# A change to a kernel

A Trainium2 kernel in raw Bass. Each change is traced through the code before it is run; then its result is given, and at the end why.

## The inputs

From the reference program:

~~~python
D_MODEL = 1024
BATCH = 1
SEQ = 512
DEPTH = 1
CHUNK = 64
Q_BLOCK = 128
SB_HEADS = 8
SB_HEAD_DIM = 64
SB_WIDTH = SB_HEADS * SB_HEAD_DIM
RET_HEADS = 4
RET_KEY_DIM = 128
RET_VALUE_DIM = 128
RET_QK_WIDTH = RET_HEADS * RET_KEY_DIM
RET_V_WIDTH = RET_HEADS * RET_VALUE_DIM
D_FF = 4 * D_MODEL
RMS_EPS = 1e-6
GN_EPS = 1e-5
ROPE_BASE = 10000.0
SPLIT_SIZES = (SB_WIDTH, SB_WIDTH, SB_WIDTH,
               RET_QK_WIDTH, RET_QK_WIDTH, RET_V_WIDTH, RET_V_WIDTH,
               D_MODEL, D_MODEL)
SPLIT_POINTS = tuple(int(p) for p in np.cumsum(SPLIT_SIZES)[:-1])
W_IN_COLS = int(sum(SPLIT_SIZES))
kernel_name = "sandwich_macaron_stickbreak_retention_hybrid"
_drawn_inputs = setup_inputs
def setup_inputs(seed: int = 0) -> dict:
    key = jax.random.key(seed)
    ks = jax.random.split(key, 20)
    def dense(k, fan_in, fan_out):
        return jax.random.normal(k, (DEPTH, fan_in, fan_out), jnp.float32) * fan_in ** -0.5
    def gain(k):
        return 1.0 + 0.02 * jax.random.normal(k, (DEPTH, D_MODEL), jnp.float32)
    return {
        "x": jax.random.normal(ks[0], (BATCH, SEQ, D_MODEL), jnp.float32),
        "g_ffn1_pre": gain(ks[1]),
        "g_ffn1_post": gain(ks[2]),
        "w_ffn1_gate": dense(ks[3], D_MODEL, D_FF),
        "w_ffn1_up": dense(ks[4], D_MODEL, D_FF),
        "w_ffn1_down": dense(ks[5], D_FF, D_MODEL),
        "g_mix_pre": gain(ks[6]),
        "w_in": dense(ks[7], D_MODEL, W_IN_COLS),
        "w_proj_sb": dense(ks[8], SB_WIDTH, D_MODEL),
        "w_proj_ret": dense(ks[9], RET_V_WIDTH, D_MODEL),
        "w_out": dense(ks[10], D_MODEL, D_MODEL),
        "g_mix_post": gain(ks[11]),
        "g_ffn2_pre": gain(ks[12]),
        "g_ffn2_post": gain(ks[13]),
        "w_ffn2_gate": dense(ks[14], D_MODEL, D_FF),
        "w_ffn2_up": dense(ks[15], D_MODEL, D_FF),
        "w_ffn2_down": dense(ks[16], D_FF, D_MODEL),
    }
def setup_inputs(seed=0):
    import zlib
    import numpy as np
    out = dict(_drawn_inputs(seed))
    spreads = {}
    factors = {'g_ffn1_pre': 2.904,
     'g_ffn1_post': 4.391,
     'g_mix_post': 11.022,
     'g_ffn2_pre': 19.849,
     'g_ffn2_post': 33.831}
    for name, (base, spread) in spreads.items():
        noise = np.random.default_rng([zlib.crc32(name.encode()), seed]).standard_normal(out[name].shape)
        drawn = base * np.exp(spread * noise) if base else spread * noise
        out[name] = __import__('jax').numpy.asarray(drawn.astype(out[name].dtype))
    for name, factor in factors.items():
        out[name] = (out[name] * factor).astype(out[name].dtype)
    return out
~~~

## The kernel

This version passes the check below. Parts that the changes do not touch are left out, as marked.

~~~python
from contextlib import ExitStack
import numpy as np
import concourse.bass as bass
from concourse import mybir
ALU = mybir.AluOpType
ACT = mybir.ActivationFunctionType
F32 = mybir.dt.float32
F32R = mybir.dt.float32r
P = 128
T = 512
D = 1024
KD = D // P
TT = T // P
FF = 4096
NF = FF // P
SBH, SBD = 8, 64
RH, RD = 4, 128
PAIRS = SBH * SBD // P
RMS_EPS, GN_EPS = 1e-6, 1e-5
ARENA = 212832
UNIT = KD * P
SLOTS = 4
AHEAD = 2
HALF = T // 2
KH = KD // 2
PRODUCTS = 7
NG = NF // 2
PE_ORDER = (1, 2, 6, 7, 5, 4, 3)
SPLIT_ORDER = (1, 2, 7, 6, 5, 4, 3)
# ... lines 30 to 33 left out
PLACE = {7: 0, 5: 1, 4: 2, 3: 3, 1: 4, 2: 5, 6: 6}
RAW11, RAW21, RAW12, RAW22 = range(4)
FIRST_SPLITS = ((RAW11, 0, UNIT), (RAW21, 0, UNIT // 2), (RAW21, UNIT // 2, UNIT // 2), (RAW12, 0, UNIT // 2),
                (RAW12, UNIT // 2, UNIT // 2), (RAW22, 0, UNIT // 2), (RAW22, UNIT // 2, UNIT // 2))
FIRST_FREE = {1: 5, 2: 5, 6: 6, 3: 7}
def made(p, m):
# ... lines 40 to 57 stand in the diff
CONST_BYTES = 2080
LINE = 2048
GAP = 512
UP_OFF = 64
ENTRY_OFF = 32
# ... lines 63 to 75 left out
    half = RD // 2
# ... lines 77 to 86 left out
def schedule_heads():
# ... lines 88 to 97 left out
        step, half = n // 2, n % 2
# ... lines 99 to 107 left out
            group += [("split", tile) for tile in steps[step]]
# ... lines 109 to 118 left out
    lead, last = 2 * KD + 4, per_pair * PAIRS - 6
    need = (len(FILLS) - 1) * KD
    events, at = fill[:lead], lead
# ... lines 122 to 130 left out
        at = upto
# ... lines 132 to 146 left out
def build(nc, x, gains, w_gate1, w_up1, w_down1, w_in, w_proj_sb, w_proj_ret, w_out,
          w_gate2, w_up2, w_down2, const, decay_t, rope_t, x_mid, out):
    with ExitStack() as ctx:
        base = -(-nc.sbuf_base // 32) * 32
        ctx.enter_context(nc.sbuf_tensor("arena", [P, ARENA // 4], F32))
        top = [0]
        def place(name, shape, dt=F32, at=None):
            size = -(-int(np.prod(shape[1:])) * 4 // 32) * 32
            off = top[0] if at is None else at
            if at is None:
                top[0] += size
            assert off + size <= ARENA, (name, off + size)
            return nc.alloc_sbuf_tensor_at(name, shape, dt, offset=base + off), off + size
# ... lines 160 to 166 left out
        x_tok, _ = place("x_tok", [P, TT, D])
        h_at = top[0]
        h_hi, _ = place("h_hi", [P, KD, T], F32R)
        h_lo, _ = place("h_lo", [P, KD, T], F32R)
        w_raw, _ = place("w_raw", [P, SLOTS, UNIT])
        w_hi, w_lo, u_hi, u_lo, w_sum = [], [], [], [], []
# ... lines 173 to 183 left out
        act_at = raster + 2 * PRODUCTS * UNIT * 4 + GAP
# ... lines 185 to 188 left out
        s4, _ = place("s4", [P, KH, HALF], at=e)
# ... lines 190 to 194 left out
        s1, _ = place("s1", [P, KH, HALF], at=e)
        s1_lo, e = place("s1_lo", [P, KH, HALF], F32R, at=e)
        s2_hi, e = place("s2_hi", [P, KH, HALF], F32R, at=e)
        s2, _ = place("s2", [P, KH, HALF], at=e)
        s2_lo, e = place("s2_lo", [P, KH, HALF], F32R, at=e)
        s3_hi, e = place("s3_hi", [P, KH, HALF], F32R, at=ea)
        s3, _ = place("s3", [P, KH, HALF], at=e)
        s3_lo, e = place("s3_lo", [P, KH, HALF], F32R, at=e)
        a1, e1 = place("a1", [P, KD, HALF], at=e)
        m7_c, _ = place("m7_c", [P, T], at=e)
# ... lines 205 to 213 left out
        for i in range(LEFT):
            l_hi.append(place(f"l_hi{i}", [P, CHUNKS, HALF], F32R, at=e)[0])
            l_lo.append(place(f"l_lo{i}", [P, CHUNKS, HALF], F32R, at=e + UNIT * 4)[0])
            e += 2 * UNIT * 4
        assert e <= act_at
# ... lines 219 to 221 left out
        xn_m, e = place("xn_m", [P, 2, D], at=e)
        assert e <= small_at
        g_m, e = place("g_m", [P, 2, D], at=act_at + 2 * NG * HALF * 4)
        junk_m, e = place("junk_m", [P, D], at=e)
# ... lines 226 to 233 stand in the diff
        assert e <= ea
        decay, e = place("decay", [P, RH, T], at=mix_at)
        rope, e = place("rope", [P, 2, T], at=e)
        region = e
        assert region % GAP == 0
        en = region + 6 * D * 4
# ... lines 240 to 257 left out
        oe = (small_at - 4 * PAIRS * T * 4) // GAP * GAP
        assert e3 <= oe, (e3, oe)
        o_sb_hi, e4 = place("o_sb_hi", [P, PAIRS, T], F32R, at=oe)
        o_sb_lo, e4 = place("o_sb_lo", [P, PAIRS, T], F32R, at=e4)
# ... lines 262 to 273 stand in the diff
        raw_full = [sem(f"raw_full{i}") for i in range(SLOTS)]
        w_hi_done, w_lo_done, unit_done = sem("w_hi_done"), sem("w_lo_done"), sem("unit_done")
        ident_in, const_in, tables_in = sem("ident_in"), sem("const_in"), sem("tables_in")
        x_in = [sem(f"x_in{t}") for t in range(TT)]
        g_in = [sem(f"g_in{i}") for i in range(6)]
        y_ready, y_squared, y_std, y_rstd, y_scaled, x_done = (
            sem("y_ready"), sem("y_squared"), sem("y_std"), sem("y_rstd"), sem("y_scaled"), sem("x_done"))
        x_squared, x_std, x_rstd, xn_done, xt_done, h_hi_done, h_lo_done = (
            sem("x_squared"), sem("x_std"), sem("x_rstd"), sem("xn_done"), sem("xt_done"), sem("h_hi_done"),
            sem("h_lo_done"))
        silu_done, a_done = sem("silu_done"), sem("a_done")
        f_sum, l_hi_done, l_lo_done = sem("f_sum"), sem("l_hi_done"), sem("l_lo_done")
# ... lines 286 to 300 left out
        z_ready, l_step, sp_raw, sp_ready, cum_done, s_done = (
            sem("z_ready"), sem("l_step"), sem("sp_raw"), sem("sp_ready"), sem("cum_done"), sem("s_done"))
        w_raw_done, w_masked, w_ret, o_done = sem("w_raw_done"), sem("w_masked"), sem("w_ret"), sem("o_done")
        osb_hi_done, osb_lo_done = sem("osb_hi_done"), sem("osb_lo_done")
        v_summed, v_centred = sem("v_summed"), sem("v_centred")
        x_spilled, x_early, x_back, tri_done = sem("x_spilled"), sem("x_early"), sem("x_back"), sem("tri_done")
        sp_hi_done, sp_lo_done, cum_hi_done, cum_lo_done = (
            sem("sp_hi_done"), sem("sp_lo_done"), sem("cum_hi_done"), sem("cum_lo_done"))
        gn_copied, gn_squared, gn_var, gn_std = (
            sem("gn_copied"), sem("gn_squared"), sem("gn_var"), sem("gn_std"))
        gate_abs, gate_exp, gate_ln, gate_log, gate_scaled, gate_made = (
            sem("gate_abs"), sem("gate_exp"), sem("gate_ln"), sem("gate_log"), sem("gate_scaled"), sem("gate_made"))
# ... lines 313 to 318 stand in the diff
                return
            eng.wait_ge(s, value)
        def cum_count(i):
            return 6 * (i // 8) + min(i % 8 + 1, 6) if i >= 0 else 0
        def c(col, n=P):
            return cst[:, col:col + n]
        events = schedule_heads()
        score_tiles = [e[1] for e in events if e[0] == "z"]
        sb_tiles = [t for t in score_tiles if t[1] < 2]
        ret_tiles = [t for t in score_tiles if t[1] == 2]
# ... lines 329 to 331 left out
        O_SB, O_RET, FILL = 4, 5, 6
        GATE_BANK = (6, 7)
        G_PRE1, G_POST1, G_PRE_MIX, G_POST_MIX, G_PRE2, G_POST2 = range(6)
# ... lines 335 to 338 left out
        LAST = SLOTS
        def merge_bank(par, j):
            return ((6, 7, 0, 1), (2, 3, 4, 5))[par][j]
        def v_slot(j):
            return j + 1 if j in (4, 5) else j % SLOTS
# ... lines 344 to 350 stand in the diff
            return slice(t * P, (t + 1) * P)
        def tile_bank(n, t, dh):
            return (6 + dh, 5 * dh)[t - 2] if n == 0 and t >= 2 else 2 * t + dh
        def block_of(n, t, dh):
            return ps[:, tile_bank(n, t, dh), :].rearrange("p (k c) -> p k c", c=P)
        def channels_of(half):
            return slice(half * KH, (half + 1) * KH)
        def pair_cols(tile):
            return tile[:, :].rearrange("p (f t) -> p f t", f=2)
        def bank_cols(bank):
            return ps[:, bank, :].rearrange("p (f t) -> p f t", f=2)
# ... lines 362 to 372 left out
        def bank_two(first):
            return ps[:, first:first + 3:2, :]
        N_T = 4 * (NG - 1)
        T_ORDER = (7, 6, 4, 5)
        N_SUMS = 3 * (NG - 1)
        FIRST_AT = {RAW11: (u_hi[PLACE[1]], u_lo[PLACE[1]]), RAW21: (u_hi[PLACE[2]], u_lo[PLACE[2]]),
                    RAW12: (u_hi[PLACE[6]], u_lo[PLACE[6]]), RAW22: (b22_hi, b22_lo)}
        def split_tiles(p, m):
            return (b22_hi, b22_lo) if isinstance(p, int) and p == 1 and m == 3 else (u_hi[PLACE[m]], u_lo[PLACE[m]])
        block = ctx.enter_context(nc.Block())
# ... lines 383 to 389 stand in the diff
                return w.rearrange("(k p) c -> p k c", p=P)[:, :, bass.ts(f, P)]
            def rows(w, f):
                return w[bass.ts(f, P), :].rearrange("p (k c) -> p k c", k=KD)
            def gain(i):
                sp_eng.dma_start(G_TILE[i], gains[i].unsqueeze(0).broadcast_to([P, D])).then_inc(g_in[i], 16)
            def ffn_loads(fi, u0, wg, wu, wd, x_src):
                ud = u0 + PRODUCTS * NG
                def block(slot, p):
                    w = wg if slot in (RAW11, RAW21) else wu
# ... lines 399 to 480 left out
            for c0 in (C_VSB, C_VR):
                for j in range(4):
                    src = w_in[2 * j * P:(2 * j + 2) * P, c0 * P:c0 * P + T].rearrange("(k p) c -> p k c", p=P)
                    load(u, u % SLOTS, src)
                    u += 1
            sp_eng.wait_ge(unit_done, U_V)
            sp_eng.dma_start(decay[:, :, :], decay_t).then_inc(tables_in, 16)
            for t in range(TT):
                sp_eng.wait_ge(x_done, t + 1)
                sp_eng.dma_start(x_mid[tok(t), :], x_tok[:, t, :]).then_inc(x_spilled, 16)
            sp_eng.wait_ge(unit_done, U_V + 6)
            sp_eng.dma_start(rope[:, :, :], rope_t).then_inc(tables_in, 16)
# ... lines 493 to 514 stand in the diff
                sp_eng.dma_start(out[tok(t), :], x_tok[:, t, :]).then_inc(out_stored, 16)
            for half in range(2):
                sp_eng.wait_ge(x_done, 3 * TT + half)
                cs = slice(half * T, (half + 1) * T)
                sp_eng.dma_start(out[tok(TT - 1), cs], x_tok[:, TT - 1, cs]).then_inc(out_stored, 16)
            sp_eng.wait_ge(out_stored, 16 * (TT + 1))
        @block.tensor
        def _(pe):
            def evacuated(f):
                kind, p = FILLS[f]
                if kind in ("q", "k"):
                    pe.wait_ge(q_lo_done, 2 * p + "qk".index(kind) + 1)
# ... lines 527 to 542 left out
            def row_product(bank, s_hi, s_lo, slot, col, first, last):
                wh, wl = w_hi[slot][:, col:col + T], w_lo[slot][:, col:col + T]
                pe.matmul(ps[:, bank, :], s_hi, wh, start=first, stop=False)
                pe.matmul(ps[:, bank, :], s_hi, wl, start=False, stop=False)
                return pe.matmul(ps[:, bank, :], s_lo, wh, start=False, stop=last)
            def unit(u, slot, bank, hi, lo, nk=KD):
                pe.wait_ge(w_lo_done, u + 1)
                for k in range(nk):
                    last = product(bank, (slot, k * P), hi[:, k, :], lo[:, k, :], k == 0, k == nk - 1)
                last.then_inc(unit_done, 1)
# ... lines 553 to 567 left out
            def first_gate_head():
                pe.wait_ge(lo_first, 2)
                wh, wl = FIRST_AT[RAW11]
                for part in range(2):
# ... lines 572 to 575 left out
                    for f in range(2):
                        o = ps[:, B_GATE[0][0], f * HALF:(f + 1) * HALF]
                        for k in (2 * part, 2 * part + 1):
                            cols = slice((2 * k + f) * P, (2 * k + f + 1) * P)
# ... lines 580 to 585 left out
            def blocks(bank, weights, hi, lo, first, last):
                for f in range(2):
                    o = ps[:, bank, f * HALF:(f + 1) * HALF]
                    for k in range(KH):
                        col = (2 * k + f) * P
                        wh, wl = weights[0][:, col:col + P], weights[1][:, col:col + P]
                        pe.matmul(o, wl, hi[:, k, :], start=first and f == 0 and k == 0, stop=False,
                                  skip_group_check=True)
                        pe.matmul(o, wh, hi[:, k, :], start=False, stop=False, skip_group_check=True)
                        mm = pe.matmul(o, wh, lo[:, k, :], start=False, stop=last and k == KH - 1,
                                       skip_group_check=True)
                return mm
# ... lines 598 to 780 left out
            for ev in events:
# ... lines 782 to 840 left out
                elif ev[0] == "o":
# ... lines 842 to 855 left out
                    pe.matmul(o, vv, wt[:, no % 4, 0:W], start=(b == TT - 1), stop=True,
                              skip_group_check=True).then_inc(o_done, 1)
                    no += 1
                elif ev[0] == "gate":
                    j, k = ev[1], ev[2]
                    if k == 0:
                        pe.wait_ge(w_lo_done, U_MERGE + j + 1)
                        evacuated(len(FILLS) - 2 + j)
                    mm = product(GATE_BANK[j], (j, k * P), h_hi[:, k, :], h_lo[:, k, :], k == 0, k == KD - 1)
                    if k == KD - 1:
                        mm.then_inc(unit_done, 1)
                elif ev[0] == "gn_d":
                    pe.wait_ge(gn_copied, ev[1] + 1)
# ... lines 869 to 903 stand in the diff
                mm.then_inc(unit_done, 1)
            def last_out(t, halves=(0, 1)):
                if halves == (0, 1):
                    for k in range(KD - LAST, KD):
                        if t == 0:
                            pe.wait_ge(w_lo_done, U_OUT + k + 1)
                            pe.wait_ge(m_lo_done, k + 1)
                        for dh in halves:
                            mm = out_part(k, t, dh)
# ... lines 913 to 934 left out
        def _(act_eng):
            act_eng.dma_start(cst[:, 0:MEAN], const[:, 0:MEAN]).then_inc(ident_in, 16)
            act_eng.preload_act_table_set("sqrt_and_others")
            def split(u, slot, turn, cols=UNIT):
                act_eng.wait_ge(raw_full[slot], turn * 16 + 16)
                wait(act_eng, unit_done, u - (SLOTS - 1))
                act_eng.activation(w_hi[slot][:, 0:cols], w_raw[:, slot, 0:cols], ACT.Copy).then_inc(w_hi_done, 1)
            def split_u(u):
                if u < U_END:
                    split(u, u % SLOTS, raw_turn(u), unit_cols(u))
            def y_spread(n, t, last_unit=None):
# ... lines 946 to 956 left out
                first = n != 1 and t >= 2
                cs = slice(T if first else 0, D)
# ... lines 959 to 1232 left out
            for ev in chain_first(events):
# ... lines 1234 to 1301 left out
                elif ev[0] == "gn_e":
                    p = ev[1]
                    gate = gn_l[:, p, :]
# ... lines 1305 to 1310 left out
                    act_eng.activation(gate, gate, ACT.Exp, scale=-1.0).then_inc(gate_exp, 1)
                    act_eng.wait_ge(gate_exp, p + 1)
                    act_eng.activation(gate, gate, ACT.Ln, bias=1.0).then_inc(gate_ln, 1)
                elif ev[0] == "gn_g":
                    p = ev[1]
                    act_eng.wait_ge(gate_scaled, p + 1)
                    act_eng.activation(gn_t[:, :], gn_t[:, :], ACT.Exp).then_inc(gate_made, 1)
                elif ev[0] == "gn_f":
# ... lines 1319 to 1343 stand in the diff
            for i in range(PRODUCTS):
                first_hi(1, U_UP2, i)
            last2 = U_OUT + KD - 1
            y_spread(1, 0, last2)
# ... lines 1348 to 1364 left out
        def _(dve):
            def split(u, slot, cols=UNIT):
                dve.wait_ge(w_hi_done, u + 1)
                dve.tensor_tensor(w_lo[slot][:, 0:cols], w_raw[:, slot, 0:cols],
                                  w_hi[slot][:, 0:cols].bitcast(F32), ALU.subtract).then_inc(w_lo_done, 1)
            def split_u(u):
                if u < U_END:
                    split(u, u % SLOTS, unit_cols(u))
# ... lines 1373 to 1381 left out
            def into_stream(n, t, g, gain_half, halves=1):
# ... lines 1383 to 1389 left out
                for i in range(halves):
                    cs = slice(i * w, (i + 1) * w)
# ... lines 1392 to 1743 left out
            for ev in chain_first(events):
# ... lines 1745 to 1748 left out
                if ev[0] == "mm" and ev[2] == KD - 1:
# ... lines 1750 to 1762 left out
                    elif kind in ("qr", "kr"):
# ... lines 1764 to 1767 left out
                        lo, hi = slice(0, RD // 2), slice(RD // 2, RD)
# ... lines 1769 to 1812 left out
                elif ev[0] == "gn_e":
                    p = ev[1]
                    gate = gn_l[:, p, :]
# ... lines 1816 to 1822 left out
                    dve.scalar_tensor_tensor(out=gn_t[:, :], in0=gn_t[:, :], scalar=-0.5, in1=gate, op0=ALU.mult,
                                             op1=ALU.add).then_inc(gate_scaled, 1)
                elif ev[0] == "gn_g":
                    p = ev[1]
                    dve.wait_ge(gn_v, 2 * p + 1)
                    dve.wait_ge(gate_made, p + 1)
                    dve.tensor_tensor(gn_t[:, :], gn_c[:, :], gn_t[:, :], ALU.mult).then_inc(gn_v, 1)
                elif ev[0] == "gn_f":
                    p = ev[1]
# ... lines 1832 to 1860 stand in the diff
                first_lo(U_UP2, i)
            dve.wait_ge(g_in[G_POST_MIX], 16)
            dve.wait_ge(x_back, 32 + 16 * TT)
            into_stream(1, 0, G_POST_MIX, 1.0)
            dve.wait_ge(g_in[G_PRE2], 16)
            normalise(2, 0, G_PRE2)
            into_stream(1, 1, G_POST_MIX, 1.0)
            normalise(2, 1, G_PRE2)
            into_stream(1, 2, G_POST_MIX, 1.0)
# ... lines 1870 to 1883 left out
        def _(pool):
            def weight_sums(fi, ud, wd):
                for step, (j, d) in enumerate(((1, 1), (0, 0), (1, 0))):
                    for q in range(DOWN_UNITS):
# ... lines 1888 to 1893 left out
                        src = wd.rearrange("(g j p) c -> p g j c", j=2, p=P)[:, 2 * q:2 * q + 2, j, d * T:(d + 1) * T]
# ... lines 1895 to 1898 left out
            for ev in events:
                if ev[0] == "z" and ev[1][1] == 0:
# ... lines 1901 to 1906 left out
                    for hh in range(2 if b > 0 else 0):
                        pool.wait_ge(sp_ready, nl + hh + 1)
                        wait(pool, cum_lo_done, cum_count(nl + hh - 2))
                        first = cum[:, hh, (b - 1) * P:b * P]
                        if b == TT - 1:
                            pool.tensor_copy(first, sp[:, hh, 0:P]).then_inc(cum_done, 1)
                        else:
                            pool.tensor_copy(first, sp[:, hh, 0:P])
                            pool.tensor_tensor(cum[:, hh, b * P:T - P], cum[:, hh, b * P:T - P],
                                               sp[:, hh, P:T - b * P], ALU.add).then_inc(cum_done, 1)
                    nl += 2
                elif ev[0] == "s":
                    zi = score_tiles.index(ev[1])
                    pool.wait_ge(w_raw_done, nw + 1)
                    pool.affine_select(out=wt[:, zi % 4, 0:P], in_=wt[:, zi % 4, 0:P], pattern=[[1, P]],
# ... lines 1922 to 1927 stand in the diff
_GAINS = ("g_ffn1_pre", "g_ffn1_post", "g_mix_pre", "g_mix_post", "g_ffn2_pre", "g_ffn2_post")
def kernel(**inputs):
    import concourse.bacc as bacc
    from concourse.bass_utils import run_bass_kernel_spmd
# ... lines 1932 to 1947 left out
~~~

## The check

Each version is built for the chip and then run in the instruction-level simulator with its race detector on. The run must end, and the outputs must be finite and agree with the reference within bounds. A version can fail by a data race, a semaphore race, a deadlock, NaN or inf, wrong values, a read of memory that it has not written, or a refusal by the build. The simulator fills memory that was never written with NaN and refuses most reads of bytes that still belong to an earlier tile.

## Change 1, to the kernel above

~~~diff
--- before.py
+++ after.py
@@ -40,18 +40,23 @@
     return p * PRODUCTS + PE_ORDER.index(m) + 1
 def splits(p, m):
     return p * PRODUCTS + SPLIT_ORDER.index(m) + 1
+PLAIN = 2
+GATE_PAIRS = (KD - PLAIN) // 2
 U_UP1 = 0
 U_DOWN1 = U_UP1 + PRODUCTS * NG
 U_V = U_DOWN1 + PRODUCTS * DOWN_UNITS
 U_HEADS = U_V + 8
 U_MERGE = U_HEADS + 5 * PAIRS
-U_OUT = U_MERGE + 4 * KD
+U_GATES = U_MERGE + 4 * PLAIN
+U_PROJ = U_GATES + -(-PRODUCTS * GATE_PAIRS // SLOTS) * SLOTS
+GATES_END = U_PROJ - U_GATES - PRODUCTS * GATE_PAIRS + 1
+U_OUT = U_PROJ + 2 * (KD - PLAIN)
 U_UP2 = U_OUT + KD
 U_DOWN2 = U_UP2 + PRODUCTS * NG
 U_END = U_DOWN2 + PRODUCTS * DOWN_UNITS
 def raw_turn(u):
     return (u // SLOTS - (PRODUCTS - SLOTS) * NG // SLOTS * ((u >= U_DOWN1) + (u >= U_DOWN2))
-            - 9 * ((u >= U_V) + (u >= U_END)))
+            - 9 * ((u >= U_V) + (u >= U_END)) - ((U_PROJ - U_GATES) // SLOTS - GATE_PAIRS) * (u >= U_PROJ))
 C_QSB, C_KSB, C_VSB, C_QR, C_KR, C_VR, C_GR, C_GATE_SB, C_GATE_RET = 0, 4, 8, 12, 16, 20, 24, 28, 36
 IDENT, EPS, MEAN, NEG_TRI, NEG_ONES = 0, 128, 130, 258, 386
 CONST_COLS = 514
@@ -226,8 +231,8 @@
         quarter = NG * HALF * 4
         g_f, e = place("g_f", [P, 2, D], at=act_at + 4096 - GAP)
         b22_hi, e = place("b22_hi", [P, UNIT], F32R, at=e + ENTRY_OFF)
-        a21_hi, e = place("a21_hi", [P, KH, HALF], F32R, at=act_at + quarter + 4096)
-        b22_lo, e = place("b22_lo", [P, UNIT], F32R, at=act_at + quarter + 12288 - GAP + ENTRY_OFF)
+        b22_lo, e = place("b22_lo", [P, UNIT], F32R, at=act_at + quarter + 2048 + ENTRY_OFF)
+        a21_hi, e = place("a21_hi", [P, KH, HALF], F32R, at=-(-e // GAP) * GAP)
         a21_lo, e = place("a21_lo", [P, KH, HALF], F32R, at=act_at + 2 * quarter + 4096)
         xn_f, e = place("xn_f", [P, 2, D], at=act_at + 3 * quarter + 4096)
         junk_f, e = place("junk_f", [P, D], at=e)
@@ -262,12 +267,26 @@
         o_r_hi, e4 = place("o_r_hi", [P, RH, T], F32R, at=e4)
         gn_l, _ = place("gn_l", [P, RH, T], at=e4)
         o_r_lo, e4 = place("o_r_lo", [P, RH, T], F32R, at=e4)
-        sig, e6 = place("sig", [P, 4, T], at=region)
-        tm, e6 = place("tm", [P, 2, 2, T], at=e6)
-        assert e6 <= en - GAP
-        m_hi, e5 = place("m_hi", [P, KD, T], F32R, at=en - GAP)
-        m_lo, e5 = place("m_lo", [P, KD, T], F32R, at=e5)
-        assert e5 <= oe, (e5, oe)
+        h_sum, e6 = {}, act_at
+        for m in (6, 7, 5, 3):
+            hi, e6 = place(f"h_sum_hi{m}", [P, KH, HALF], F32R, at=e6)
+            whole, _ = place(f"h_sum{m}", [P, KH, HALF], at=e6)
+            lo, e6 = place(f"h_sum_lo{m}", [P, KH, HALF], F32R, at=e6)
+            h_sum[m] = (hi, lo, whole)
+        sigs = []
+        for i in range(2 * GATE_PAIRS - 1):
+            tile, e6 = place(f"sig{i}", [P, 2, T], at=e6)
+            sigs.append(tile)
+        assert e6 <= oe, (e6, oe)
+        sig_last, e6 = place("sig_last", [P, 2, T], at=0)
+        sigs.append(sig_last)
+        tm_plain, e6 = place("tm_plain", [P, 2, T], at=e6)
+        m_plain, e6 = place("m_plain", [P, PLAIN, 2, T], F32R, at=e6)
+        assert e6 <= TT * D * 4
+        h_whole, e6 = place("h_whole", [P, KD, T], at=en + 4 * TT * T * 2)
+        tm, e6 = place("tm", [P, 2, 2, T], at=act_at)
+        m_rest, e6 = place("m_rest", [P, KD - PLAIN, 2, T], F32R, at=act_at + 14848)
+        assert e6 <= oe, (e6, oe)
         ps = ctx.enter_context(nc.psum_tensor("ps", [P, 8, T], F32))
         def sem(name):
             return ctx.enter_context(nc.semaphore(name))
@@ -313,6 +332,9 @@
         gn_v, or_hi_done, or_lo_done = sem("gn_v"), sem("or_hi_done"), sem("or_lo_done")
         sig_done, tm_done, m_done, m_hi_done, m_lo_done = (
             sem("sig_done"), sem("tm_done"), sem("m_done"), sem("m_hi_done"), sem("m_lo_done"))
+        whole_copied, whole_added, mix_comb, mix_s_hi, mix_s_lo = (
+            sem("whole_copied"), sem("whole_added"), sem("mix_comb"), sem("mix_s_hi"), sem("mix_s_lo"))
+        mix_t, mix_copied, mix_summed, mix_sig = sem("mix_t"), sem("mix_copied"), sem("mix_summed"), sem("mix_sig")
         out_stored = sem("out_stored")
         def wait(eng, s, value):
             if isinstance(value, int) and value <= 0:
@@ -344,7 +366,31 @@
         def half_units(stage_unit):
             return UNIT // 2 if stage_unit % 4 >= 2 else UNIT
         def unit_cols(u):
-            return half_units(u - U_MERGE) if U_MERGE <= u < U_OUT else UNIT
+            if U_PROJ <= u < U_OUT:
+                return UNIT // 2
+            return half_units(u - U_MERGE) if U_MERGE <= u < U_GATES else UNIT
+        PROJ_BANK = ((2, 3), (4, 5))
+        MIX_UP, MIX_M2, MIX_DOWN = (6, 1), 7, 0
+        def plain_sig(d, j):
+            return sigs[2 * GATE_PAIRS - 1 - d][:, j, :]
+        def gate_cols(p, branch):
+            return sigs[2 * p + branch]
+        def sig_half(p, branch, half):
+            return gate_cols(p, branch)[:, :, half * HALF:(half + 1) * HALF]
+        def merged(d, part, cs=slice(0, T)):
+            return m_plain[:, d, part, cs] if d < PLAIN else m_rest[:, d - PLAIN, part, cs]
+        def mix_free(eng, p, m):
+            if p:
+                eng.wait_ge(unit_done, U_GATES + PRODUCTS * (p - 1) + PE_ORDER.index(m) + 1)
+            elif m == 1:
+                eng.wait_ge(w_ret, RH * TT)
+            elif m == 2:
+                eng.wait_ge(s_done, len(sb_tiles))
+                eng.wait_ge(w_ret, RH * TT)
+            elif m == 6:
+                eng.wait_ge(o_done, len(score_tiles))
+            else:
+                eng.wait_ge(unit_done, U_GATES - {7: 2, 5: 1, 4: 0, 3: 0}[m])
         def bank_pair(t):
             return ps[:, 2 * t:2 * t + 2, :]
         def tok(t):
@@ -383,7 +429,8 @@
         @block.sync
         def _(sp_eng):
             def load(u, slot, src, cols=UNIT):
-                sp_eng.wait_ge(w_lo_done, u - (SLOTS - 1))
+                if not U_PROJ <= u < U_PROJ + SLOTS - 1:
+                    sp_eng.wait_ge(w_lo_done, u - (SLOTS - 1))
                 dst = w_raw[:, slot, 0:cols].rearrange("p (k c) -> p k c", k=src.shape[1])
                 sp_eng.dma_start(dst, src).then_inc(raw_full[slot], 16)
             def cols(w, f):
@@ -493,22 +540,44 @@
             for kind, p in FILLS:
                 load(u, u % SLOTS, cols(w_in, FILL_COL[kind] + p))
                 u += 1
-            with sp_eng.Fori(0, KD) as d:
+            for d in range(PLAIN):
                 load(d * 4 + U_MERGE, 0, cols(w_in, d + C_GATE_SB))
                 load(d * 4 + U_MERGE + 1, 1, cols(w_in, d + C_GATE_RET))
                 load(d * 4 + U_MERGE + 2, 2, cols(w_proj_sb, d), UNIT // 2)
                 load(d * 4 + U_MERGE + 3, 3, cols(w_proj_ret, d), UNIT // 2)
+                if d == 0:
+                    sp_eng.wait_ge(z_ready, 12 * PAIRS - TT)
+                    for half in range(2):
+                        sp_eng.dma_start(h_whole[:, channels_of(half), :], h_hi[:, channels_of(half), :].bitcast(F32)
+                                         ).then_inc(whole_copied, 16)
+            for p in range(GATE_PAIRS):
+                for slot in (RAW11, RAW12, RAW21, RAW22):
+                    col = ((C_GATE_SB if slot in (RAW11, RAW21) else C_GATE_RET) + PLAIN + 2 * p) * P
+                    k0 = 0 if slot in (RAW11, RAW12) else KH
+                    src = w_in.rearrange("(k p) c -> p k c", p=P)[:, k0:k0 + KH, col:col + 2 * P]
+                    if p == 0:
+                        sp_eng.wait_ge(w_lo_done, U_GATES - SLOTS + slot + 1)
+                    elif slot == RAW22:
+                        sp_eng.wait_ge(w_lo_done, U_GATES + PRODUCTS * p)
+                    else:
+                        sp_eng.wait_ge(mix_t, 4 * p)
+                    sp_eng.dma_start(w_raw[:, slot, :].rearrange("p (k c) -> p k c", k=KH), src
+                                     ).then_inc(raw_full[slot], 16)
+            for i in range(2 * (KD - PLAIN)):
+                d, j = divmod(i, 2)
+                if i < SLOTS - 1:
+                    sp_eng.wait_ge(mix_t, 4 * GATE_PAIRS)
+                load(U_PROJ + i, i % SLOTS, cols((w_proj_sb, w_proj_ret)[j], d + PLAIN), UNIT // 2)
+            for k in range(KD):
+                load(U_OUT + k, k % SLOTS, rows(w_out, k))
             sp_eng.wait_ge(x_spilled, 16 * TT)
-            sp_eng.wait_ge(s_done, len(sb_tiles))
-            sp_eng.wait_ge(gn_v, 2 * PAIRS)
+            sp_eng.wait_ge(m_lo_done, KD)
+            gain(G_POST_MIX)
             for t in range(TT):
+                if t == 2:
+                    gain(G_PRE2)
+                    sp_eng.wait_ge(unit_done, U_OUT + PLAIN)
                 sp_eng.dma_start(x_tok[:, t, :], x_mid[tok(t), :]).then_inc(x_back, 16)
-            for k in range(KD):
-                if k == LAST:
-                    sp_eng.wait_ge(m_lo_done, KD)
-                    gain(G_POST_MIX)
-                    gain(G_PRE2)
-                load(U_OUT + k, k % SLOTS, rows(w_out, k))
             ffn_loads(1, U_UP2, w_gate2, w_up2, w_down2, x_mid)
             for t in range(TT - 1):
                 sp_eng.wait_ge(x_done, 2 * TT + t + 1)
@@ -869,35 +938,86 @@
                     pe.wait_ge(gn_squared, ev[1] + 1)
                     pe.matmul(ps[:, O_RET, :], c(MEAN), gn_t[:, :], start=True, stop=True).then_inc(gn_var, 1)
             pe.wait_ge(osb_lo_done, PAIRS)
-            def merge(d, par, waits, first=0):
+            def plain(d, first=0):
                 for j, (hi, lo, nk) in enumerate(((h_hi, h_lo, KD), (h_hi, h_lo, KD),
                                                   (o_sb_hi, o_sb_lo, PAIRS), (o_r_hi, o_r_lo, RH))):
                     if j < first:
                         continue
-                    if waits and j < 2:
-                        pe.wait_ge(sig_done, d * 2 - 3 + j)
-                    if waits and j >= 2:
-                        pe.wait_ge(tm_done, d * 2 - 5 + j)
-                    if not waits and par == 0 and j == 3:
+                    if d == 0 and j == 3:
                         pe.wait_ge(or_lo_done, RH)
-                    unit(d * 4 + U_MERGE + j, j, merge_bank(par, j), hi, lo, nk)
-            merge(0, 0, False, first=2)
-            merge(1, 1, False)
-            with pe.Fori(1, KD // 2) as turn:
-                d = turn * 2
-                for par in range(2):
-                    merge(d + par, par, True)
+                    unit(d * 4 + U_MERGE + j, j, merge_bank(d, j), hi, lo, nk)
+            plain(0, first=2)
+            plain(1)
+            def half_of(tiles, block):
+                half, k0 = {1: (0, 0), 2: (0, KH), 4: (1, KH)}[block]
+                return tuple(tile[:, k0:k0 + KH, half * HALF:(half + 1) * HALF] for tile in tiles)
+            def gate_product(p, m, bank):
+                stream = h_sum[m][:2] if m in h_sum else half_of((h_hi, h_lo), m)
+                end = GATES_END if p == GATE_PAIRS - 1 and m == PE_ORDER[-1] else 1
+                blocks(bank, (u_hi[PLACE[m]], u_lo[PLACE[m]]), *stream, m in (1, 2, 7), m in (2, 3, 4)
+                       ).then_inc(unit_done, end)
+            def gates(p):
+                n0, bank = U_GATES + PRODUCTS * p, MIX_UP[p % 2]
+                pe.wait_ge(w_lo_done, n0 + 1)
+                if p == 0:
+                    pe.wait_ge(sig_done, 1)
+                elif p == 1:
+                    pe.wait_ge(tm_done, 2)
+                else:
+                    pe.wait_ge(mix_sig, 4 * (p - 1))
+                gate_product(p, 1, bank)
+                pe.wait_ge(w_lo_done, n0 + 2)
+                if p == 0:
+                    pe.wait_ge(sig_done, 2)
+                else:
+                    pe.wait_ge(mix_summed, 3 * (p - 1) + 1)
+                gate_product(p, 2, MIX_M2)
+                pe.wait_ge(w_lo_done, n0 + 4)
+                pe.wait_ge(mix_copied, 3 * p + 1)
+                if p == 0:
+                    pe.wait_ge(mix_s_lo, 1)
+                gate_product(p, 6, bank)
+                if p == 0:
+                    pe.wait_ge(mix_s_lo, 2)
+                    pe.wait_ge(tm_done, 1)
+                else:
+                    pe.wait_ge(mix_summed, 3 * p)
+                gate_product(p, 7, MIX_DOWN)
+                pe.wait_ge(w_lo_done, n0 + 5)
+                pe.wait_ge(mix_copied, 3 * p + 2)
+                if p == 0:
+                    pe.wait_ge(mix_s_lo, 3)
+                gate_product(p, 5, bank)
+                pe.wait_ge(w_lo_done, n0 + 6)
+                pe.wait_ge(mix_copied, 3 * p + 3)
+                gate_product(p, 4, MIX_DOWN)
+                pe.wait_ge(w_lo_done, n0 + 7)
+                pe.wait_ge(mix_summed, 3 * p + 2)
+                if p == 0:
+                    pe.wait_ge(mix_s_lo, 4)
+                gate_product(p, 3, bank)
+            for p in range(GATE_PAIRS):
+                gates(p)
+            for d in range(PLAIN, KD):
+                for j, (hi, lo) in enumerate(((o_sb_hi, o_sb_lo), (o_r_hi, o_r_lo))):
+                    u = U_PROJ + 2 * (d - PLAIN) + j
+                    if d < 2 * PLAIN:
+                        pe.wait_ge(sig_done, 2 * PLAIN)
+                    pe.wait_ge(tm_done, 2 * (d - 2) + j + 1)
+                    unit(u, u % SLOTS, PROJ_BANK[d % 2][j], hi, lo, PAIRS)
             def out_part(k, t, dh):
-                return row_product(2 * t + dh, m_hi[:, k, tok(t)], m_lo[:, k, tok(t)], k % SLOTS, dh * T,
+                return row_product(2 * t + dh, merged(k, 0, tok(t)), merged(k, 1, tok(t)), k % SLOTS, dh * T,
                                    k == 0, k == KD - 1)
             for k in range(KD - LAST):
                 pe.wait_ge(w_lo_done, U_OUT + k + 1)
                 pe.wait_ge(m_lo_done, k + 1)
                 for t in (3, 0, 1, 2):
                     if k == 0 and t == 3:
-                        pe.wait_ge(sig_done, 2 * KD - 2)
+                        pe.wait_ge(mix_sig, 4 * GATE_PAIRS)
+                        pe.wait_ge(mix_summed, 3 * GATE_PAIRS)
+                    if k == 0 and t == 1:
                         pe.wait_ge(tm_done, 2 * KD - 2)
-                    if k == 0 and t == 1:
+                    if k == 0 and t == 2:
                         pe.wait_ge(tm_done, 2 * KD)
                     for dh in range(2):
                         mm = out_part(k, t, dh)
@@ -1319,25 +1439,107 @@
                     p = ev[1]
                     act_eng.wait_ge(gn_v, 2 * p + 2)
                     act_eng.activation(o_r_hi[:, p, :], gn_t[:, :], ACT.Copy).then_inc(or_hi_done, 1)
-            def merge(d, par, waits, first=0):
-                for j in range(4):
-                    v = j + AHEAD
-                    if j >= first:
-                        split(d * 4 + U_MERGE + v, v % SLOTS, d + raw_turn(U_MERGE) + v // SLOTS, half_units(v))
-                    if j < 2:
-                        act_eng.wait_ge(unit_done, d * 4 + U_MERGE + j + 1)
-                        if waits:
-                            act_eng.wait_ge(tm_done, d * 2 - 3 + j)
-                        act_eng.activation(sig[:, 2 * par + j, :], ps[:, merge_bank(par, j), :], ACT.Sigmoid
-                                           ).then_inc(sig_done, 1)
+            def proj_hi(i):
+                act_eng.wait_ge(raw_full[i % SLOTS], raw_turn(U_PROJ + i) * 16 + 16)
+                if i < SLOTS - 1:
+                    act_eng.wait_ge(unit_done, U_GATES + PRODUCTS * (GATE_PAIRS - 1) + 4 + i)
+                else:
+                    act_eng.wait_ge(unit_done, U_PROJ + i - (SLOTS - 1))
+                act_eng.activation(w_hi[i % SLOTS][:, 0:UNIT // 2], w_raw[:, i % SLOTS, 0:UNIT // 2], ACT.Copy
+                                   ).then_inc(w_hi_done, 1)
+            def gate_hi(p, m):
+                slot = PLACE[m]
+                mix_free(act_eng, p, m)
+                if m in (1, 2, 3):
+                    raw = {1: RAW11, 2: RAW21, 3: RAW22}[m]
+                    act_eng.wait_ge(raw_full[raw], (p + raw_turn(U_GATES)) * 16 + 16)
+                    src = w_raw[:, raw, :]
+                else:
+                    act_eng.wait_ge(mix_t, 4 * p + T_ORDER.index(m) + 1)
+                    src = w_sum[slot][:, :]
+                end = GATES_END if p == GATE_PAIRS - 1 and m == SPLIT_ORDER[-1] else 1
+                act_eng.activation(u_hi[slot][:, :], src, ACT.Copy).then_inc(w_hi_done, end)
+            def h_sum_hi(n, m):
+                act_eng.wait_ge(mix_comb, 4)
+                act_eng.activation(h_sum[m][0][:, :, :], h_sum[m][2][:, :, :], ACT.Copy).then_inc(mix_s_hi, 1)
+            def plain_gate(d, j):
+                act_eng.wait_ge(unit_done, d * 4 + U_MERGE + j + 1)
+                if d == 0:
+                    act_eng.wait_ge(s_done, len(sb_tiles))
+                else:
+                    act_eng.wait_ge(gn_v, 2 * PAIRS)
+                act_eng.activation(plain_sig(d, j), ps[:, merge_bank(d, j), :], ACT.Sigmoid).then_inc(sig_done, 1)
+            def merged_hi(d):
                 act_eng.wait_ge(m_done, d + 1)
-                act_eng.activation(m_hi[:, d, :], tm[:, par, 0, :], ACT.Copy).then_inc(m_hi_done, 1)
-            merge(0, 0, False, first=2)
-            merge(1, 1, False)
-            with act_eng.Fori(1, KD // 2) as turn:
-                d = turn * 2
-                for par in range(2):
-                    merge(d + par, par, True)
+                t = tm_plain[:, 0, :] if d < PLAIN else tm[:, d % 2, 0, :]
+                act_eng.activation(merged(d, 0), t, ACT.Copy).then_inc(m_hi_done, 1)
+            def mix_keep(p, m, bank):
+                branch, half = {1: (0, 0), 6: (0, 1), 7: (1, 1)}[m]
+                act_eng.wait_ge(unit_done, U_GATES + PRODUCTS * p + PE_ORDER.index(m) + 1)
+                if p == 0:
+                    act_eng.wait_ge(mix_comb, 4)
+                elif p == GATE_PAIRS - 1:
+                    act_eng.wait_ge(tm_done, 2 * PLAIN)
+                act_eng.activation(sig_half(p, branch, half), bank_cols(bank), ACT.Copy).then_inc(mix_copied, 1)
+            def gate_sig(p, n, branch, half, bank=None):
+                if bank is None:
+                    act_eng.wait_ge(mix_summed, 3 * p + n)
+                    src = sig_half(p, branch, half)
+                else:
+                    act_eng.wait_ge(unit_done, U_GATES + PRODUCTS * (p + 1))
+                    src = bank_cols(bank)
+                act_eng.activation(sig_half(p, branch, half), src, ACT.Sigmoid).then_inc(mix_sig, 1)
+            def gates(p):
+                bank = MIX_UP[p % 2]
+                last = p == GATE_PAIRS - 1
+                gate_hi(p, 5)
+                gate_hi(p, 4)
+                mix_keep(p, 1, bank)
+                gate_hi(p, 3)
+                if not last:
+                    gate_hi(p + 1, 1)
+                gate_sig(p, 1, 0, 0)
+                mix_keep(p, 6, bank)
+                if not last:
+                    gate_hi(p + 1, 2)
+                mix_keep(p, 7, MIX_DOWN)
+                if last:
+                    proj_hi(0)
+                    proj_hi(1)
+                else:
+                    gate_hi(p + 1, 7)
+                    gate_hi(p + 1, 6)
+                gate_sig(p, 2, 1, 1)
+                gate_sig(p, 3, 0, 1)
+                if last:
+                    proj_hi(2)
+                gate_sig(p, 0, 1, 0, bank)
+            split_u(U_MERGE + 4)
+            split_u(U_MERGE + 5)
+            plain_gate(0, 0)
+            plain_gate(0, 1)
+            split_u(U_MERGE + 6)
+            split_u(U_MERGE + 7)
+            for n, m in enumerate((6, 7, 5, 3)):
+                h_sum_hi(n, m)
+            merged_hi(0)
+            gate_hi(0, 1)
+            gate_hi(0, 2)
+            plain_gate(1, 0)
+            gate_hi(0, 7)
+            plain_gate(1, 1)
+            gate_hi(0, 6)
+            merged_hi(1)
+            for p in range(GATE_PAIRS):
+                gates(p)
+            for d in range(PLAIN, KD):
+                for i in (2 * (d - PLAIN) + 3, 2 * (d - PLAIN) + 4):
+                    if i < 2 * (KD - PLAIN):
+                        proj_hi(i)
+                if d == KD - 1:
+                    split_u(U_OUT)
+                    split_u(U_OUT + 1)
+                merged_hi(d)
             act_eng.preload_act_table_set("sqrt_and_others")
             for k in range(AHEAD, KD):
                 split_u(U_OUT + k)
@@ -1832,29 +2034,139 @@
                     dve.wait_ge(or_hi_done, p + 1)
                     dve.tensor_tensor(o_r_lo[:, p, :], gn_t[:, :], o_r_hi[:, p, :].bitcast(F32), ALU.subtract
                                       ).then_inc(or_lo_done, 1)
-            def merge(d, par, waits, first=0):
-                for j in range(4):
-                    v = j + AHEAD
-                    if j >= first:
-                        split(d * 4 + U_MERGE + v, v % SLOTS, half_units(v))
-                    if j >= 2:
-                        dve.wait_ge(unit_done, d * 4 + U_MERGE + j + 1)
-                        dve.wait_ge(sig_done, d * 2 + j - 1)
-                        if waits and j == 2:
-                            dve.wait_ge(m_lo_done, d - 1)
-                        dve.tensor_tensor(tm[:, par, j - 2, :], sig[:, 2 * par + j - 2, :], ps[:, merge_bank(par, j), :],
-                                          ALU.mult).then_inc(tm_done, 1)
+            def gate_lo(p, m):
+                slot = PLACE[m]
+                dve.wait_ge(w_hi_done, U_GATES + PRODUCTS * p + SPLIT_ORDER.index(m) + 1)
+                if m in (1, 2, 3):
+                    src = w_raw[:, {1: RAW11, 2: RAW21, 3: RAW22}[m], :]
+                else:
+                    if m in (6, 7):
+                        dve.wait_ge(mix_t, 4 * p + {7: 2, 6: 3}[m])
+                    src = w_sum[slot][:, :]
+                end = GATES_END if p == GATE_PAIRS - 1 and m == SPLIT_ORDER[-1] else 1
+                dve.tensor_tensor(u_lo[slot][:, :], src, u_hi[slot][:, :].bitcast(F32), ALU.subtract
+                                  ).then_inc(w_lo_done, end)
+            def gate_sum(p, m):
+                for raw in {7: (RAW12, RAW22), 6: (RAW11,), 4: (RAW21,), 5: ()}[m]:
+                    dve.wait_ge(raw_full[raw], (p + raw_turn(U_GATES)) * 16 + 16)
+                mix_free(dve, p, m)
+                if m in (6, 4):
+                    dve.wait_ge(mix_t, 4 * p + T_ORDER.index(m))
+                raw11, raw21, raw12, raw22 = (w_raw[:, i, :] for i in range(SLOTS))
+                a, b, op = {7: (raw22, raw12, ALU.subtract), 6: (w_sum[PLACE[7]][:, :], raw11, ALU.add),
+                            4: (raw21, w_sum[PLACE[6]][:, :], ALU.subtract), 5: (raw12, raw11, ALU.subtract)}[m]
+                dve.tensor_tensor(w_sum[PLACE[m]][:, :], a, b, op).then_inc(mix_t, 1)
+            def h_sums():
+                dve.wait_ge(whole_added, 32)
+                dve.wait_ge(o_done, len(score_tiles))
+                a11, a21 = h_whole[:, 0:KH, 0:HALF], h_whole[:, 0:KH, HALF:T]
+                a12, a22 = h_whole[:, KH:KD, 0:HALF], h_whole[:, KH:KD, HALF:T]
+                s1, s2, s3, s4 = (h_sum[m][2][:, :, :] for m in (5, 6, 7, 3))
+                dve.tensor_tensor(s3, a11, a21, ALU.subtract).then_inc(mix_comb, 1)
+                dve.wait_ge(mix_comb, 1)
+                dve.tensor_tensor(s2, a22, s3, ALU.subtract).then_inc(mix_comb, 1)
+                dve.wait_ge(mix_comb, 2)
+                dve.tensor_tensor(s1, s2, a11, ALU.add).then_inc(mix_comb, 1)
+                dve.wait_ge(mix_comb, 3)
+                dve.tensor_tensor(s4, a12, s2, ALU.subtract).then_inc(mix_comb, 1)
+            def h_sum_lo(n, m):
+                hi, lo, whole = h_sum[m]
+                dve.wait_ge(mix_s_hi, n + 1)
+                dve.tensor_tensor(lo[:, :, :], whole[:, :, :], hi[:, :, :].bitcast(F32), ALU.subtract
+                                  ).then_inc(mix_s_lo, 1)
+            def gated(d, j):
+                if d < PLAIN:
+                    dve.wait_ge(unit_done, d * 4 + U_MERGE + 2 + j + 1)
+                    dve.wait_ge(sig_done, 2 * d + j + 1)
+                    if d:
+                        dve.wait_ge(m_lo_done, d)
+                    bank, t, gate = merge_bank(d, 2 + j), tm_plain[:, j, :], plain_sig(d, j)
+                else:
+                    p, f = divmod(d - PLAIN, 2)
+                    dve.wait_ge(unit_done, U_PROJ + 2 * (d - PLAIN) + j + 1)
+                    dve.wait_ge(mix_sig, 4 * p + 4)
+                    if d >= PLAIN + 2:
+                        dve.wait_ge(m_lo_done, d - 1)
+                    bank, t, gate = PROJ_BANK[d % 2][j], tm[:, d % 2, j, :], gate_cols(p, j)[:, f, :]
+                dve.tensor_tensor(t, gate, ps[:, bank, :], ALU.mult).then_inc(tm_done, 1)
+            def merged_sum(d):
+                t = tm_plain if d < PLAIN else tm[:, d % 2]
                 dve.wait_ge(tm_done, d * 2 + 2)
-                dve.tensor_tensor(tm[:, par, 0, :], tm[:, par, 0, :], tm[:, par, 1, :], ALU.add).then_inc(m_done, 1)
+                dve.tensor_tensor(t[:, 0, :], t[:, 0, :], t[:, 1, :], ALU.add).then_inc(m_done, 1)
+            def merged_lo(d):
+                t = tm_plain[:, 0, :] if d < PLAIN else tm[:, d % 2, 0, :]
                 dve.wait_ge(m_hi_done, d + 1)
-                dve.tensor_tensor(m_lo[:, d, :], tm[:, par, 0, :], m_hi[:, d, :].bitcast(F32), ALU.subtract
-                                  ).then_inc(m_lo_done, 1)
-            merge(0, 0, False, first=2)
-            merge(1, 1, False)
-            with dve.Fori(1, KD // 2) as turn:
-                d = turn * 2
-                for par in range(2):
-                    merge(d + par, par, True)
+                dve.tensor_tensor(merged(d, 1), t, merged(d, 0).bitcast(F32), ALU.subtract).then_inc(m_lo_done, 1)
+            def gate_add(p, n):
+                branch, half, m, bank = {1: (0, 0, 2, MIX_M2), 2: (1, 1, 5, MIX_UP[p % 2]), 3: (0, 1, 4, MIX_DOWN)}[n]
+                dve.wait_ge(mix_copied, 3 * p + {1: 1, 2: 3, 3: 2}[n])
+                dve.wait_ge(unit_done, U_GATES + PRODUCTS * p + PE_ORDER.index(m) + 1)
+                t = sig_half(p, branch, half)
+                dve.tensor_tensor(t, t, bank_cols(bank), ALU.add).then_inc(mix_summed, 1)
+            def gates(p):
+                last = p == GATE_PAIRS - 1
+                if p:
+                    gate_lo(p, 6)
+                gate_lo(p, 5)
+                gate_lo(p, 4)
+                if p == 0:
+                    h_sum_lo(2, 5)
+                gate_add(p, 1)
+                gate_lo(p, 3)
+                if p == 0:
+                    h_sum_lo(3, 3)
+                if not last:
+                    gate_lo(p + 1, 1)
+                    gate_lo(p + 1, 2)
+                    gate_sum(p + 1, 7)
+                    gate_sum(p + 1, 6)
+                    gate_lo(p + 1, 7)
+                else:
+                    split_u(U_PROJ)
+                    split_u(U_PROJ + 1)
+                gate_add(p, 2)
+                if not last:
+                    gate_sum(p + 1, 4)
+                    gate_sum(p + 1, 5)
+                gate_add(p, 3)
+                if last:
+                    split_u(U_PROJ + 2)
+            split_u(U_MERGE + 4)
+            split_u(U_MERGE + 5)
+            h_sums()
+            split_u(U_MERGE + 6)
+            split_u(U_MERGE + 7)
+            gated(0, 0)
+            gated(0, 1)
+            merged_sum(0)
+            h_sum_lo(0, 6)
+            h_sum_lo(1, 7)
+            merged_lo(0)
+            gate_lo(0, 1)
+            gate_lo(0, 2)
+            gate_sum(0, 7)
+            gate_sum(0, 6)
+            gate_lo(0, 7)
+            gate_lo(0, 6)
+            gated(1, 0)
+            gated(1, 1)
+            merged_sum(1)
+            gate_sum(0, 4)
+            gate_sum(0, 5)
+            merged_lo(1)
+            for p in range(GATE_PAIRS):
+                gates(p)
+            for d in range(PLAIN, KD):
+                for i in (2 * (d - PLAIN) + 3, 2 * (d - PLAIN) + 4):
+                    if i < 2 * (KD - PLAIN):
+                        split_u(U_PROJ + i)
+                if d == KD - 1:
+                    split_u(U_OUT)
+                    split_u(U_OUT + 1)
+                gated(d, 0)
+                gated(d, 1)
+                merged_sum(d)
+                merged_lo(d)
             for k in range(AHEAD, KD):
                 split_u(U_OUT + k)
             for i in range(PRODUCTS):
@@ -1922,6 +2234,10 @@
                                        compare_op=ALU.is_gt, fill=0.0, base=0, channel_multiplier=-1
                                        ).then_inc(w_masked, 1)
                     nw += 1
+            pool.wait_ge(whole_copied, 32)
+            for half in range(2):
+                pool.dma_start(h_whole[:, channels_of(half), :], h_lo[:, channels_of(half), :].bitcast(F32),
+                               accum_op=ALU.add).then_inc(whole_added, 16)
             weight_sums(1, U_DOWN2, w_down2)
 _WEIGHTS = ("w_ffn1_gate", "w_ffn1_up", "w_ffn1_down", "w_in", "w_proj_sb", "w_proj_ret", "w_out",
             "w_ffn2_gate", "w_ffn2_up", "w_ffn2_down")
~~~

### Trace

1. Hunks in order.
 - Constants: 8 plain merge units, then a Strassen-like gate phase of `GATE_PAIRS`=3 pairs × 7 products, then 12 projection units. `raw_turn` is adjusted.
 - `b22_lo` and `a21_hi` move.
 - `sig`, `tm`, `m_hi` and `m_lo` give way to `h_sum`, `sigs`, `sig_last`, `tm_plain`, `m_plain`, `h_whole`, `tm`, `m_rest`.
 - Nine semaphores and the helpers `mix_free`, `merged`, `sig_half` are added.
 - SP: merge loop unrolled, `h_whole` copies, gate/projection loads, gains and `x_back` moved.
 - PE, ACT, DVE: the three merge bodies are replaced.
 - Pool: two accumulating DMAs.

2. Counts. `U_GATES`=`U_MERGE`+8, `U_PROJ`=`U_GATES`+24, `GATES_END`=24-21+1=4, `U_OUT`=`U_PROJ`+12. Twenty single steps and one of 4 make 24 on `w_hi_done`, `w_lo_done` and `unit_done`. Each raw slot is loaded 3 times over 24/4=6 nominal turns, so the correction of 3 at `U_PROJ` is right. The Trainium skill's quick reference speaks of compute semaphores stepping by 1. Is a step of 4 refused? Its wording contrasts with DMA's 16 and shows no build check; this stays a small risk.

3. Bytes, relative to `act_at`. `h_sum` 6, 7, 5, 3 take 8192 each: 0–32768. `sigs[0..4]` take 4096 each: 32768–53248. `tm` takes 0–8192. `m_rest` takes 14848–39424, 4096 per d (d=4 is 23040–27136). At offset 0, `sig_last` 4096 + `tm_plain` 4096 + `m_plain` 8192 = 16384, equal to `TT * D * 4`. The `oe` sums cannot be formed; asserts guard them.

4. Does `tm` or `m_rest` overwrite live `h_sum`? `gated(2,0)` waits `unit_done` ≥ `U_PROJ`+1, after every gate product. `m_rest` d=6,7 covers `sigs[0]` and part of `sigs[1]`, read by d=2,3 only; DVE finished those long before `m_done` reaches 7.

5. Raw slots. For p=1, RAW11, RAW12, RAW21 wait `mix_t` 4, and RAW22 waits `w_lo_done` `U_GATES`+7. Are the direct splits of RAW11 and RAW21 finished by then? On DVE, `gate_lo(p,1)` and `gate_lo(p,2)` precede `gate_sum(p,7)`, and each waited for ACT's hi copy. DVE is strict FIFO, so `mix_t` covers them. Projection slots 0–2 use `mix_t` 12; slot 3 waits `w_lo_done` `U_PROJ`, reached only by the final step of 4, the RAW22 split.

6. Algebra. `h_sums` gives s3=a11-a21, s2=a21+a22-a11, s1=a21+a22, s4=a12-s2. `gate_sum` gives 7: b22-b12; 6: that plus b11; 5: b12-b11; 4: b21 minus sum 6, so product 4 is added. Bank UP holds P1, then P1+P6, then +P5, then +P3. The adds give C11=P1+P2, C22=P7+(P1+P6+P5), C21=(P1+P6)+(P7+P4); C12 comes from the bank. Branch and half in `mix_keep`, `gate_add` and `gate_sig` agree. `first` on 1, 2, 7 clears each bank once; 6, 5, 3 and 4 accumulate.

7. PSUM banks. p=0: UP=6 waits `sig_done` 1, bank 7 waits `sig_done` 2, bank 0 waits `tm_done` 1. p=1: UP=1 waits `tm_done` 2, the reader of bank 1. p=2: UP=6 waits `mix_sig` 4. Inside a pair, product 6 waits `mix_copied` 3p+1, product 5 waits 3p+2, product 4 waits 3p+3, product 3 waits `mix_summed` 3p+2. So no product writes a bank being read. Projection banks 2,3 wait `sig_done` 4, banks 4,5 `tm_done` 3 and 4. The output waits 14 before t=1 and 16 before t=2, and `mix_sig` 12 with `mix_summed` 9 before t=3.

8. Deadlock, first pair. DVE's `gate_lo(0,6)` comes before `gated(1,0)` and needs ACT's `gate_hi(0,6)`, which follows `plain_gate(1,1)`. That needs `unit_done` for plain(1) j=1, whose splits are made earlier on both engines. ACT's `gate_hi(0,5)` needs `mix_t` 4; DVE makes it after `gated(1,1)`, which needs only plain units and both sigmoids. No cycle.

9. Middle pair p=1. ACT issues hi 5, 4, keep 1, hi 3, next 1, sig 1, keep 6, next 2, keep 7, next 7, next 6. DVE's lo 6, 5, 4, add 1, lo 3, next 1, next 2, sum 7 wait for earlier ACT items and products 1, 2, 6, 7. Next 7 needs `mix_t` from sum 7, which needs product 7 only, and that waits `mix_summed` 3. Product 5 needs keep 6; add 2 needs product 5 and keep 7; sum 4 needs product 4, which needs keep 7. All close.

10. Last pair and projections. `proj_hi(0..2)` wait the 4th to 6th products of p=2: 7, 5, 4, in places 0, 1, 2. `proj_hi(3)` waits all of the gates. At d=4, i=7,8 needs units up to 4, which need `tm_done` 5 from `gated(2,0)`... one step more: unit 4 is d=4, j=0, waiting 2·2+1=5, which is `gated(2,0)`'s increment (plain made 4). At d=7, `split_u(U_OUT)` needs unit 8, waiting `tm_done` 9, made at d=4.

11. `sigs` reuse. `plain_sig(0)` is `sig_last`, `plain_sig(1)` is `sigs[4]`. Pair 2 rewrites both; `mix_keep(2,1)` waits `tm_done` 4, after both plain reads. In-place `h_sum_lo` writes over `whole`, but waits `mix_s_hi`, ACT's read of it.

12. Output tail. `x_back` t=0,1 overwrite `sig_last` and `tm_plain` after `m_lo_done` 8. t=2,3 overwrite `m_plain` and wait `unit_done` `U_OUT`+2; the printed loop increments after all four t of k, so d=0,1 are read.

13. `b22_hi` (11808–15904) and `b22_lo` (18464–22560) cover `m_rest` d=2,3. ACT's split of `U_OUT`+7 waits `unit_done` `U_OUT`+4 before `first_hi`, so k=2,3 are finished. `a21_hi` (23040 up, if `act_at` is GAP-aligned) covers d=4, and `a21_lo` d=7, read by `last_out`; the writers' lines are left out. They need transposes of normalised tokens, and PE matmuls complete in program order, which would cover it if those transposes are issued behind `last_out`. `g_f` (3584–11776) clears `m_rest`; `G_TILE` is left out. If `G_POST_MIX` sat in `g_m` at 32768 it would hit d=6,7; the `_f` placements grouped with `b22` and `a21` point to `g_f`.

14. `h_whole`: does the accumulate meet a half-landed copy? Pool waits `whole_copied` 32, the full sum of both copies, and DVE waits `whole_added` 32. An accumulating DMA must come from GpSimd, as it does. The tiles formerly at `en`+16384 are left out; `z_ready` 44 is the guard. ACT's first write of `sig_last` waits `s_done` and follows `gn_v` 8 in its own `gn_f`.

15. Weighing. No printed line fails. The riskiest access is `m_rest` under the FFN2 entry tiles, closed for `b22` by the `unit_done` wait of the `U_OUT`+7 split. What remains is the hidden overlays of `h_whole`, `a21` and the gains. The forecast is a pass, with a data race as the likeliest alternative.

Verdict before the run: it passes the check (chance of passing: 73 in 100).

### Result

The version deadlocked.

~~~text
DeadlockException: Deadlock detected!
simulate(): machine quiescent with 7 timeline(s) still parked — deadlock:
  Core 0: DVE waits for an instruction of its own.
  The program has branches, so an instruction said to be still to come may never run.
  Core 0: DVE is stuck at I-9619 (TensorTensor, kernel.py:2047): mix_t (Sem233) is 2 and must be >= 3. DVE I-9633 (TensorTensor, kernel.py:2058) would add 1, but comes 7 instructions after this wait, on the same engine; 9 more instructions would add to it.
  Core 0: ACT is stuck at I-7543 (Activation, kernel.py:1475): m_done (Sem225) is 1 and must be >= 2. DVE I-9629 (TensorTensor, kernel.py:2095) would add 1, but comes 5 instructions after I-9619, where DVE is stuck; 6 more instructions would add to it.
  Core 0: PL is stuck at I-10869 (DMACopy, kernel.py:2207): t1_made (Sem160) is 8 and must be >= 9. DVE I-10311 (TensorTensor, kernel.py:1842) would add 1, but comes 349 instructions after I-9619, where DVE is stuck; 7 more instructions would add to it.
  Core 0: PE is stuck at I-3680 (EventSemaphore, just before kernel.py:661): w_lo_done (Sem105) is 207 and must be >= 208. DVE I-9619 (TensorTensor, kernel.py:2047) would add 1, but DVE is stuck at it; 135 more instructions would add to it.
  Core 0: SP is stuck at I-396 (DMACopy, kernel.py:564): mix_t (Sem233) is 2 and must be >= 4. DVE I-9633 (TensorTensor, kernel.py:2058) would add 1, but comes 7 instructions after I-9619, where DVE is stuck; 9 more instructions would add to it.
~~~

## Trying a fix

DVE is stuck with `mix_t` at 2 and 3 required. That is `gate_lo(0, 6)`, whose wait is `4 * p + 3`. `T_ORDER` makes the sums 7, 6, 4, 5, so count 3 is `gate_sum(0, 4)`, which the added prologue places later on DVE, after `merged_sum(1)`: the engine waits for itself. Step 8 checked only ACT's part. ACT's `m_done` 2, PE's `w_lo_done` 208 and SP's `mix_t` 4 follow from DVE's stop; Pool's `t1_made` waits on DVE too. The count should stay: sum 4 reads `w_sum[PLACE[6]]`, which the low part likely overwrites in place. A repair must put low 6 after sum 4 and before low 5, to keep `SPLIT_ORDER`. The head of `gates(p)` already does so for later pairs; only pair 0 has the slip.

~~~diff
--- before.py
+++ after.py
@@ -2106,6 +2106,5 @@
             def gates(p):
                 last = p == GATE_PAIRS - 1
-                if p:
-                    gate_lo(p, 6)
+                gate_lo(p, 6)
                 gate_lo(p, 5)
                 gate_lo(p, 4)
@@ -2148,5 +2147,4 @@
             gate_sum(0, 6)
             gate_lo(0, 7)
-            gate_lo(0, 6)
             gated(1, 0)
             gated(1, 1)
~~~

Sums 4 and 5 now precede low 6, so `mix_t` is 4 when it waits for 3. `gated(1, 0)` and `merged_lo(1)` need only plain units and ACT items that do not wait for low 6. PE's product 6 gets `w_lo_done` 208 from the moved call, and the order of increments stays 1, 2, 7, 6, 5, 4, 3. No byte or count changes. What remains is a race in left-out overlays that the deadlock hid, so a pass is likely but not sure. Chance of passing: 75 in 100.

The patched version passed the check.

The run confirms that pair 0's order closes and that no later fault was hidden in the simulator (not run on a chip). The patch cures the fault: every wait stays. It adds order: low 6 and PE's product 6 now follow `merged_lo(1)`. By the printed waits, sum 4 placed ahead of low 6 in the prologue would also do. The forecast's "need only plain units and ACT items" is false: `gated(1, 0)` also waits `m_lo_done` 1, made earlier on DVE. The in-place overwrite is a guess at left-out lines.

## Why change 1 failed

The rule comes from the code and the message: an instruction must not wait on an increment made only by a later instruction of its own queue. Before the change, the printed merge body kept it: DVE's waits on its own `tm_done` and `m_lo_done` came after the instructions that increment them.

A chip would hang as well (not run): the Trainium skill gives VectorE a strict FIFO queue, and the wait holds on every schedule.

The trace in hindsight. Step 8 went wrong. It said `gate_lo(0,6)` "needs ACT's `gate_hi(0,6)`" and concluded "No cycle", taking the `w_hi_done` wait as the only one. Later lines of `gate_lo`, `if m in (6, 7):` and its `mix_t` wait, were not evaluated. The same step placed the fourth increment, sum 5, after `gated(1,1)`, and the diff prints sum 4 directly before sum 5, so the other half of the cycle was one line away. Its "needs only plain units and both sigmoids" also omits `gated`'s wait for `m_lo_done` 1, which is harmless because `merged_lo(0)` is issued earlier on DVE.

Step 9 is also false in one detail: sum 7 does not need "product 7 only". `gate_sum` also waits `raw_full` of `RAW12` and `RAW22`, and SP's load of `RAW22` for the next pair waits for low 3 of the current pair, which DVE issues earlier. Its "Next 7 needs `mix_t` from sum 7" holds for ACT's hi split; DVE's lo 7 waits for sum 6. The steady loop still closes, since there sums 4 and 5 of the next pair are issued in `gates(p)`, before that pair's `gate_lo(p + 1, 6)`.

Step 2's small risk about a semaphore step of 4 caused nothing here: the failing run stopped before any `GATES_END` increment, and the patched version passed with those increments in place. Step 15's "No printed line fails" is false for the same reason as step 8. The hidden overlays that it weighed as the likeliest trouble raised nothing in the patched version's run.

To carry over. Wherever a queue is ordered by hand, as in the prologue of a software-pipelined loop, take each wait of a helper at its call, every branch included, and where its own queue alone makes the increments, count it against those issued earlier on that queue. Do not assume that the loop body's order holds in the prologue.
